# A change to a kernel

A Trainium2 kernel in raw Bass. Each change is traced through the code before it is run; then its result is given, and at the end why.

## The inputs

From the reference program:

~~~python
D_MODEL = 1024
BATCH = 1
SEQ = 128
DEPTH = 2
DEC_BATCH = 1
DEC_SEQ = 512
PAST_LEN = 128
GRID_W = 64
N_BRANCH = 4
BR_W = 256
MLA_H = 4
MLA_NOPE = 64
MLA_ROPE = 32
MLA_V = 64
MLA_Q_LORA = 256
MLA_KV_LORA = 128
GDN_H = 4
GDN_DK = 64
GDN_DV = 64
GDN_CHUNK = 64
SHORT_K = 3
HY_W = 256
HY_BANDS = 16
HY_EMB = 1 + 2 * HY_BANDS
HY_FH = 64
HY_SLOW_DECAY = math.log(1e-2) / 1.5
HY_FAST_DECAY = math.log(1e-2) / 0.3
DA_H = 4
DA_DK = 32
DA_DV = 64
D_FF = 4 * D_MODEL
ROPE_BASE = 10000.0
Q_BLOCK = 128
EPS = 1e-6
IN_SPLITS = (MLA_Q_LORA, MLA_KV_LORA, MLA_ROPE,
             GDN_H * GDN_DK, GDN_H * GDN_DK, GDN_H * GDN_DV, GDN_H * GDN_DV, 2 * GDN_H, 2 * GDN_H,
             3 * HY_W,
             DA_H * 2 * DA_DK, DA_H * 2 * DA_DK, DA_H * DA_DV,
             N_BRANCH * D_MODEL)
kernel_name = 'hybrid_diffusion_prefix_trunk'
~~~

The reference program's inputs, by name, type and shape:

~~~text
x_prompt: float32 [1, 128, 1024]
x_sample: float32 [1, 512, 1024]
cache_mla_ckv: float32 [1, 2, 128, 128]
cache_mla_kpe: float32 [1, 2, 128, 32]
cache_diff_k: float32 [1, 2, 128, 4, 2, 32]
cache_diff_v: float32 [1, 2, 128, 4, 64]
state_gdn: float32 [1, 2, 2, 4, 64, 64]
c: float32 [1, 1024]
c_ctx: float32 [1024]
w_ada: float32 [2, 1024, 6144]
b_ada: float32 [2, 6144]
norm_mix_w: float32 [2, 1024]
norm_mlp_w: float32 [2, 1024]
w_in: float32 [2, 1024, 7088]
mla_q_norm_w: float32 [2, 256]
mla_w_uq: float32 [2, 256, 384]
mla_kv_norm_w: float32 [2, 128]
mla_w_ukv: float32 [2, 128, 512]
gdn_conv_w: float32 [2, 3, 768]
gdn_a_log: float32 [2, 2, 4]
gdn_dt_bias: float32 [2, 2, 4]
gdn_norm_w: float32 [2, 64]
hy_conv_w: float32 [2, 3, 768]
hy_conv_b: float32 [2, 768]
hy_f_w1: float32 [2, 33, 64]
hy_f_b1: float32 [2, 64]
hy_f_w2: float32 [2, 64, 64]
hy_f_b2: float32 [2, 64]
hy_f_w3: float32 [2, 64, 512]
hy_f_freq: float32 [2, 64]
hy_d: float32 [2, 256]
da_lq1: float32 [2, 32]
da_lk1: float32 [2, 32]
da_lq2: float32 [2, 32]
da_lk2: float32 [2, 32]
da_norm_w: float32 [2, 64]
w_branch: float32 [2, 4, 256, 1024]
w_out: float32 [2, 1024, 1024]
mlp_w1: float32 [2, 1024, 4096]
mlp_w2: float32 [2, 4096, 1024]
final_norm_w: float32 [1024]
~~~

## The kernel

This version passes the check below. Parts that the changes do not touch are left out, as marked.

~~~python
import math
from contextlib import ExitStack
import numpy as np
import concourse.bass as bass
from concourse import mybir
F32 = mybir.dt.float32
F32R = mybir.dt.float32r
ALU = mybir.AluOpType
ACT = mybir.ActivationFunctionType
AX = mybir.AxisListType
P = 128
D = 1024
KC = D // P
DEPTH = 2
# ... lines 15 to 24 left out
RING = 4
N_EARLY, N_LATE = 16, 32
LANDING = (0, 6, 11, 14, 16)
N_ADA = N_EARLY + N_LATE
N_WIN, N_GATE, N_OUT = 24, 32, 8
GROUPS = 4
N_GROUP = 2 * KC + N_EARLY // GROUPS
BRANCHES = (1, 2, 0, 3)
N_FLOW = 22
PACK = 4
# ... lines 35 to 37 left out
B_MLP = B_OUT + N_OUT
N_BLOCKS = B_MLP + GROUPS * N_GROUP
PER_SLOT = N_BLOCKS // RING
def mlp_at(q):
    return B_MLP + q + (q + 2) // 4
def early_at(j):
    return B_MLP + 5 * j + 2
W_GATE, W_OUT, W_MLP = N_WIN, N_WIN + N_GATE, N_WIN + N_GATE + N_OUT
# ... lines 46 to 97 left out
    def __init__(self, sem, per_layer, base=0, unit=1):
        self.sem, self.per_layer, self.base, self.unit = sem, per_layer, base, unit
    def nth(self, l, n):
        return self.sem, (l * self.per_layer + (self.base + n)) * self.unit
class Chain:
    def __init__(self, eng, sem, per_layer):
        self.eng, self.sem, self.per_layer, self.n, self.l = eng, sem, per_layer, 0, 0
    def link(self, ins):
        ins.then_inc(self.sem, 1)
        self.n += 1
        self.eng.wait_ge(self.sem, self.l * self.per_layer + self.n)
def trunk(nc, ins, outs, links):
    ctx = ExitStack()
    with ctx:
        def sb(name, shape):
            return ctx.enter_context(nc.sbuf_tensor(name, shape, F32))
        def signal(name, per_layer, base=0, unit=1):
            return Signal(ctx.enter_context(nc.semaphore(name)), per_layer, base, unit)
        def sbr(name, shape):
            return ctx.enter_context(nc.sbuf_tensor(name, shape, F32R))
# ... lines 118 to 136 left out
        with ExitStack() as mixer:
# ... lines 138 to 142 left out
            bout = mixer.enter_context(nc.sbuf_tensor("bout", [P, 4, 2, T], F32))
# ... lines 144 to 158 left out
        psA = ctx.enter_context(nc.psum_tensor("ps_aux", [P, 4, 512], F32))
# ... lines 160 to 162 left out
        def c_(name, rows=slice(0, P)):
            a, w = CON[name]
            return con[rows, a:a + w]
# ... lines 166 to 273 left out
        d_o = d_vf
        d_prob, d_prob2, d_prob_t = Carve(at_mq + 2 * T)(2, T), Carve(at_mk + 2 * KEYS)(2, T), Carve(at_mv)(2, T)
        d_osq = Carve(at_mq)(2, T)
# ... lines 277 to 300 left out
        ring_in = [signal(f"ring_in{j}", PER_SLOT, 1, 16) for j in range(RING)]
        block_done = signal("block_done", N_BLOCKS, RING + N_EARLY)
# ... lines 303 to 410 left out
        do_squared = signal("do_squared_and_root_ready", 2)
# ... lines 412 to 422 left out
        proj_used = signal("proj_used", N_GATE)
# ... lines 424 to 437 left out
        hid_ready = signal("hid_ready", 32)
# ... lines 439 to 543 left out
        def step_places():
            places = []
            for i in range(N_FLOW):
                three = i >= N_FLOW - (3 * U - 2 * N_FLOW)
                places += [5 * i + 2] * three + [5 * i + 4, 5 * i + 5]
            return [0] + places
        PLACES = step_places()
        def gate_behind(w):
            return next(q for q in range(PLACES[3 * w], 5 * N_FLOW) if q % 5 == 4) // 5 + 2
# ... lines 553 to 568 left out
        def held(eng, *event):
            eng.wait_ge(*event)
            eng.nop().then_inc(held_waits.sem, 1)
        block = ctx.enter_context(nc.Block())
        @block.sync
        def _(sp):
            sp.dma_start(cond[:], ins["cond"]).then_inc(cond_in.sem, 16)
            sp.dma_start(con[:, 0:CON_FIRST], ins["const"][:, 0:CON_FIRST]).then_inc(const_in.sem, 16)
            sp.dma_start(x[:], ins["x"]).then_inc(x_in.sem, 16)
            def load(l, place, dram, at, subs, more=0):
                sp.wait_ge(block_done.sem, l * N_BLOCKS + more + (N_EARLY + place + 1))
                src = dram[l, at].rearrange("o p (s m) -> p (o s) m", m=P)
                j = place % RING
                sp.dma_start(ring[:, j, 0:subs, :], src).then_inc(ring_in[j].sem, 16)
            def queries_store(l, s):
                part = (q_high, d_q)[s]
                for r in (2 * s, 2 * s + 1):
                    for g in range(4):
                        sp.dma_start(q_parts[32 * r:32 * r + 32, :, g], part[32 * g:32 * g + 32]).then_inc(parts_out.sem, 16)
            def keys_load(c, a, b, at, g0, g1):
                for r in range(4):
                    dst = z_both.bitcast(F32)[32 * r:32 * r + 32, at:at + (g1 - g0) * (b - a)]
                    src = k_parts[r % 2, 32 * g0:32 * g1, c, a:b].rearrange("(g i) t -> i g t", g=g1 - g0)
                    sp.dma_start(dst.rearrange("p (g t) -> p g t", g=g1 - g0), src).then_inc(keys_in.sem, 16)
            def queries_load(l, n):
                c, tt = divmod(n, NT)
                if n:
                    sp.wait_ge(*queries_in.nth(l, n))
                sp.dma_start(q_stack[n % 2].bitcast(F32), q_parts[:, c, :, tt * P:(tt + 1) * P])\
                    .then_inc(queries_in.sem, 16)
            def stream(l, place, first, n, dram, subs):
                with sp.Fori(0, n // RING) as i:
                    for j in range(RING):
                        load(l, place + j, dram, bass.ds(i * RING + (first + j), 1), subs, i * RING)
            for j in range(RING):
                n, m = LANDING[j], LANDING[j + 1]
                src = ins["w_early"][DEPTH - 1, n:m].rearrange("o p s -> p o s")
                dst = first_weights[:, n * KC:m * KC].rearrange("p (o s) m -> p o (s m)", s=KC)
                sp.dma_start(dst, src).then_inc(ring_in[j].sem, 16)
            for j in range(RING):
                sp.wait_ge(ring_in[j].sem, 16)
                src = ins["w_in"][0, j:j + 1].rearrange("o p (s m) -> p (o s) m", m=P)
                sp.dma_start(ring[:, j, 0:KC, :], src).then_inc(ring_in[j].sem, 16)
            for l in range(DEPTH):
                if l:
                    stream(l, 0, 0, N_WIN, ins["w_in"], KC)
                else:
                    stream(l, RING, RING, N_WIN - RING, ins["w_in"], KC)
                for i in range(N_GATE):
                    load(l, B_GATE + 2 * i, ins["w_gate"], slice(i, i + 1), 10)
                    load(l, B_GATE + 2 * i + 1, ins["w_late"], slice(i, i + 1), KC)
                    if i == 1:
                        sp.wait_ge(*parts_ready.nth(l, 4))
                        for s, part in enumerate((k_high, d_k)):
                            sp.dma_start(k_parts[s], part).then_inc(parts_out.sem, 16)
                    if i in (2, 3):
                        sp.wait_ge(*parts_out.nth(l, 2))
                        queries_store(l, i - 2)
                    if i == 5:
                        sp.wait_ge(*parts_out.nth(l, 18))
                        sp.wait_ge(*dv_ps.nth(l, 3))
# ... lines 630 to 633 left out
                    if i == gate_behind(NT):
                        sp.wait_ge(*s_ps.nth(l, U // 2))
                        sp.wait_ge(*keys_in.nth(l, 8))
                        for g, at in ((0, at_mq), (2, at_mk)):
                            keys_load(1, 0, T, at, g, g + 2)
                    for n in range(2, 2 * NT):
                        if i == gate_behind(U // 2 + n - 2):
                            sp.wait_ge(*s_ps.nth(l, U + 4 * (n - 1)))
                            queries_load(l, n)
                            if n == NT + 1:
                                sp.wait_ge(*keys_in.nth(l, 16))
                                keys_load(1, T, KEYS, 0, 0, 4)
                stream(l, B_OUT, 0, N_OUT, ins["w_out"], KC)
# ... lines 647 to 653 stand in the diff
                sp.dma_start(outs["y"][:, c:c + 2], h[:, c:c + 2]).then_inc(y_out.sem, 16)
            sp.wait_ge(y_out.sem, KC // 2 * 16)
        @block.gpsimd
        def _(pool):
            g = nc.gpsimd
            pool.wait_ge(x_in.sem, 16)
            pool.dma_start(par[:, 0:PAR_FIRST], ins["par"][DEPTH - 1][:, 0:PAR_FIRST]).then_inc(params_in.sem, 16)
            held(pool, block_done.sem, RING + LANDING[-2])
            pool.dma_start(con[:, CON_FIRST:CON_W], ins["const"][:, CON_FIRST:CON_W]).then_inc(const_rest_in.sem, 16)
            pool.dma_start(par[:, PAR_FIRST:PAR_W], ins["par"][DEPTH - 1][:, PAR_FIRST:PAR_W])\
                .then_inc(const_rest_in.sem, 16)
            def low_part(l, n, slot, ready=None):
                pool.wait_ge(*(ready or w_high_in.nth(l, n + 1)))
                step = 2 if l == 0 and n < 2 or W_GATE < n <= W_GATE + N_FLOW else KC
                for k in range(0, KC, step):
                    last = g.tensor_tensor(w_low[:, n % 2, k:k + step], ring[:, slot, k:k + step, :],
                                           w_high[:, n % 2, k:k + step].bitcast(F32), ALU.subtract)
                last.then_inc(w_low_in.sem, 1)
# ... lines 672 to 676 left out
            for l in range(DEPTH):
                held(pool, *residual.nth(l, 0))
                held(pool, *block_done.nth(l, 0))
                pool.dma_start(zf, ins["dft"][0:33, at_z:DFT_W]).then_inc(z_in.sem, 16)
                pool.dma_start(dft[:, 0:at_z], ins["dft"][:, 0:at_z]).then_inc(dft_in.sem, 16)
                for n in range(2):
                    low_part(l, n, n)
                held(pool, *x_scaled.nth(l, KC))
                pool.dma_start(x_kept, x[:]).then_inc(x_out.sem, 16)
                for n in range(2, 8):
                    low_part(l, n, n % RING)
# ... lines 688 to 698 left out
                for n in range(8, 14):
                    low_part(l, n, n % RING)
                pool.wait_ge(const_rest_in.sem, 32)
                pool.wait_ge(*params_in.nth(l, 1))
                def mask(s):
                    pool.wait_ge(*decay_arg.nth(l, s + 1))
                    mk = c_("maskt").rearrange("p (d j) -> p d j", d=2).unsqueeze(2).to_broadcast([P, 2, 4, P])
# ... lines 706 to 753 left out
                low_part(l, 14, 14 % RING)
# ... lines 755 to 760 left out
                low_part(l, 15, 15 % RING)
                store("state", last_state.rearrange("p d q v -> p (d q v)"), scan_done.nth(l, 5), stored)
                low_part(l, 16, 16 % RING)
                low_part(l, 17, 17 % RING)
                for n in range(18, N_WIN):
                    low_part(l, n, n % RING)
# ... lines 767 to 769 left out
                low_part(l, W_GATE, 0)
                store("dv", d_v[:, 5], dv_in.nth(l, 3), stored_kv)
                def gate_part(q):
                    i, c = divmod(q, 5)
                    if c == 2:
                        projection_low(l, i)
                        low_part(l, W_GATE + i + 1, 2 * (i + 1) % RING)
# ... lines 777 to 784 stand in the diff
                        continue
                    held(pool, *merged_ready.nth(l, d + 1))
                    if d:
                        held(pool, *x_back.nth(l, d))
                    pool.dma_start(x[:, d], x_kept[:, d]).then_inc(x_back.sem, 16)
# ... lines 790 to 796 stand in the diff
                    pool.dma_start(par[:], ins["par"][l]).then_inc(params_in.sem, 16)
                    pool.dma_start(con[:, reload], ins["const"][:, reload]).then_inc(params_in.sem, 16)
                held(pool, *mod_ready.nth(l, 2))
                for g_ in range(GROUPS):
                    for j in (*range(0 if g_ else 2 * WHOLE), *range(KC, 2 * KC)):
                        low_part(l, W_MLP + j, mlp_at(j) % RING, block_high(l, g_, j))
# ... lines 803 to 806 left out
        def _(pe):
            mm = nc.tensor.matmul
            def split_part(out, par_, k, w_, x_, first=False, final=False):
                for s in range(2):
                    last = mm(out[:, s, 0:HALF], w_[:, par_, k, :], x_[:, k, s * HALF:(s + 1) * HALF], start=first,
                              stop=final)
                return last
            def split_tile(out, par_, k, x_high, x_low):
                for w_, x_ in ((w_high, x_high), (w_high, x_low), (w_low, x_high)):
                    for s in range(2):
                        last = mm(out[:, s, 0:HALF], w_[:, par_, k, :],
                                  x_[:, k, s * HALF:(s + 1) * HALF], start=k == 0 and x_ is x_high and w_ is w_high,
                                  stop=k == KC - 1 and w_ is w_low)
                return last
            def dense_split(out, par_, x_high, x_low, low_ready, ready=None):
                for k in range(KC):
                    if ready:
                        pe.wait_ge(*ready(k))
                    split_part(out, par_, k, w_high, x_high, k == 0)
                    split_part(out, par_, k, w_high, x_low)
                pe.wait_ge(*low_ready)
                for k in range(KC):
                    last = split_part(out, par_, k, w_low, x_high, False, k == KC - 1)
                last.then_inc(block_done.sem, 1)
            def landed(l, place, turns=0):
                j = place % RING
                pe.wait_ge(ring_in[j].sem, (l * PER_SLOT + turns + (1 + place // RING + 1)) * 16)
            def rows_of(out, tiles, j=0, of=1):
                at = 2 * (PACK - 1 - j)
                for k in range(KC):
# ... lines 837 to 839 left out
            def turn_rows(l, out, n, pack=1, more=0):
                pe.wait_ge(rows_in.sem, l * N_TURN + more + (n + 1))
                mm(out, rows_kept[:, n % 2], c_("sel")[:, 0:2 * pack], start=True, stop=True).then_inc(turned_ps.sem, 1)
            def first_norm_sum():
                pe.wait_ge(squares_in.sem, KC - 1)
                for a, b in SEGS:
                    last = mm(psD[:, 0, a:b], c_("ones"), h[:, KC - 1, a:b], start=True, stop=True)
                last.then_inc(sumsq_done.sem, 1)
            def norm_sum(l, at_end):
                pe.wait_ge(*squares_in.nth(l, (1 + at_end) * (KC - 2)))
                for a, b in SEGS:
                    mm(psD[:, 0, a:b], c_("ones"), h[:, KC - 2, a:b], start=True, stop=False)
                pe.wait_ge(*x_squared.nth(l, (2 + at_end) * KC))
# ... lines 853 to 858 stand in the diff
                pe.wait_ge(*z_in.nth(l, 1))
                out = psA[0:64, 2:4, :].rearrange("p b n -> p (b n)")
                for a, b in SEGS:
                    last = mm(out[:, a:b], p_("w1", slice(0, 33)), zf[:, a:b], start=True, stop=True)
                last.then_inc(filt_ps.sem, 1)
            def first_blocks(l, which):
                n = W_MLP if which else 0
                for kk in range(0, KC, 2):
                    for b in range(2):
                        if kk == 0:
                            if which:
                                pe.wait_ge(*residual.nth(l, 7 + b))
                            pe.wait_ge(*w_low_in.nth(l, n + b + 1))
                        for k in (kk, kk + 1):
                            if b == 0:
                                pe.wait_ge(*h_high_in.nth(l, which * KC + k + 1))
                            split_part(dense_banks(b), b, k, w_high, h_high, k == 0)
                            split_part(dense_banks(b), b, k, w_low, h_high)
                for b in range(2):
                    for k in range(KC):
                        if b == 0:
                            pe.wait_ge(*h_split.nth(l, which * KC + k + 1))
                        if which == 0 and b == 0 and k == 0:
                            filter_first(l)
                        last = split_part(dense_banks(b), b, k, w_high, h_low, False, k == KC - 1)
                    last.then_inc(block_done.sem, 1)
            def win_block(l, n):
                pe.wait_ge(*w_high_in.nth(l, n + 1))
                pe.wait_ge(*dense_out.nth(l, n - 1))
                dense_split(dense_banks(n % 2), n % 2, h_high, h_low, w_low_in.nth(l, n + 1))
            for _ in range(RING):
                pe.nop().then_inc(block_done.sem, 1)
# ... lines 891 to 897 left out
            def gate_inputs(l):
                pe.wait_ge(*ab_rows_in.nth(l, 1))
                for t in range(NT):
                    last = mm(psD[:, 0, t * 16:(t + 1) * 16], ab_rows[:, t * P:(t + 1) * P], c_("pick"),
                              start=True, stop=True)
                last.then_inc(ab_ps.sem, 1)
            def hyena(l):
# ... lines 905 to 937 left out
                def middle(src, at):
                    for e in range(2):
                        for k in range(2):
                            mm(psA[0:1, 3, e * 256:(e + 1) * 256], c_("alt"), src(2 * e + k, e), start=k == 0, stop=k == 1)
                    return mm(psD[0:1, 0, at:at + 256], c_("alt"), src(4, 0), start=True, stop=True)
# ... lines 943 to 954 left out
                for t in range(NT):
                    for c in range(2):
                        c0 = 256 * (t % 2) + t // 2 if t < 4 else tok_cols(t)
                        src = hv[:, c, c0:c0 + 2 * P - 1:2] if t < 4 else hv[:, c, c0:c0 + P]
                        last = nc.tensor.transpose(psA[:, t // 2, (t % 2) * 256 + c * P:(t % 2) * 256 + (c + 1) * P],
                                                   src, c_("ident"))
# ... lines 961 to 974 left out
                for c in range(2):
# ... lines 976 to 979 left out
                    mm(out, ymid[0:1, 2, cols], c_("altrow", slice(0, 1))[:, 0:CTX], start=False, stop=True)
                pe.wait_ge(*yspec_ready.nth(l, 2))
                for c in range(2):
                    cols = slice(c * P, (c + 1) * P)
                    for e, tab in enumerate((ce, ci)):
# ... lines 985 to 988 left out
                        last = mm(out, ymid[0:1, e, cols], c_("altrow", slice(0, 1))[:, 0:256], start=False, stop=True)
                    last.then_inc(hy_ps.sem, 1)
            def gdn(l):
                def length(c):
# ... lines 993 to 998 left out
                    for a, b in ((0, 512), (512, CV)):
                        last = mm(out[:, a:b], c_("blk"), rn[:, c, a:b], start=True, stop=True)
# ... lines 1001 to 1216 left out
                def projection_parts(a, b):
# ... lines 1218 to 1225 left out
                    if b == 3 * KC:
                        last.then_inc(block_done.sem, 1)
# ... lines 1228 to 1328 left out
            def projected(l, i, out):
                pe.wait_ge(*bout_split.nth(l, i // KC + 1))
                pe.wait_ge(*proj_high_in.nth(l, i + 1))
                x_high, x_low = branch_high[i // KC % 2], bout_low[:, BRANCHES[i // KC]]
# ... lines 1333 to 1340 left out
                last.then_inc(block_done.sem, 2)
            def gate_part(l, q):
                i, c = divmod(q, 5)
                if c == 0:
                    landed(l, B_GATE + 2 * i)
                    pe.wait_ge(*w_low_in.nth(l, W_GATE + i + 1))
                    if i:
                        pe.wait_ge(*proj_used.nth(l, i))
# ... lines 1349 to 1360 left out
            def attention(l):
# ... lines 1362 to 1413 left out
                def value_tiles(n):
# ... lines 1415 to 1419 left out
                    for tt in (2 * n, 2 * n + 1):
                        if tt < NT:
                            for c in range(2):
                                last = nc.tensor.transpose(
                                    psA[:, 2 + n % 2, (tt % 2) * 256 + c * P:(tt % 2) * 256 + (c + 1) * P],
                                    d_vf[:, c, tt * P:(tt + 1) * P], c_("ident"))
# ... lines 1426 to 1446 left out
            def mla(l):
# ... lines 1448 to 1451 left out
                for n, chunks in enumerate(((0, 1), (2,))):
                    out = psA[:, 2 * n:2 * n + 2, :].rearrange("p b n -> p (b n)")
                    for c in chunks:
                        for a, b in SEGS:
                            last = mm(out[:, a:b], c_("ones"), m_sq[:, c, a:b], start=c == chunks[0],
# ... lines 1457 to 1462 left out
                for n in range(4):
                    src = (d_q if n < 2 else d_k)[:, n % 2, 0:LAT]
                    mm(psA[:, n, :], c_("rot"), src, start=True, stop=True).then_inc(d_rot_ps.sem, 1)
# ... lines 1466 to 1490 left out
                def rotated(n):
                    src = m_q[64:96, n - 1, 0:LAT] if n else kpe[64:96, 0:LAT]
                    mm(psA[64:96, (n + 3) % 4, :], c_("rot", slice(64, 96))[:, 64:96], src, start=True, stop=True)\
# ... lines 1494 to 1505 left out
            def diff_sum(l):
                pe.wait_ge(*do_squared.nth(l, 1))
                for c in range(2):
                    out = psA[:, 2 * c:2 * c + 2, :].rearrange("p b n -> p (b n)")
                    for a, b in SEGS:
                        last = mm(out[:, a:b], c_("blk"), d_osq[:, c, a:b], start=True, stop=True)
                last.then_inc(do_sum.sem, 1)
            def merge(l):
                pe.wait_ge(*pv_in.nth(l, U))
                for i in range(N_FLOW, N_GATE):
# ... lines 1516 to 1522 stand in the diff
                        split_tile(dense_banks(b), b, k, h_high, h_low)
                    landed(l, B_GATE + 2 * i + 1)
                    rows_of(tail_rows(b), ring[:, (2 * i + 1) % RING]).then_inc(gate_ps.sem, 1)
                    pe.wait_ge(*proj_used.nth(l, i))
                    if i == N_FLOW:
                        pe.wait_ge(*do_squared.nth(l, 2))
                    projected(l, i, aux_banks(b))
                    turn_rows(l, late_at(1 - b, i), i)
            def out_proj(l):
                for m in range(KC):
                    pe.wait_ge(*w_high_in.nth(l, W_OUT + m + 1))
                    if m == 1:
                        pe.wait_ge(*proj_used.nth(l, N_GATE))
                    elif m >= 2:
                        pe.wait_ge(*residual.nth(l, m - 1))
                    dense_split(aux_banks(m % 2), m % 2, z_high, z_low, w_low_in.nth(l, W_OUT + m + 1),
                                (lambda k: merged_ready.nth(l, k + 1)) if m == 0 else None)
            def quadrant_pair(l, p, early=None):
# ... lines 1541 to 1562 left out
                elif is_first(p):
# ... lines 1564 to 1570 left out
                elif is_first(p):
# ... lines 1572 to 1583 left out
                pe.wait_ge(*quadrant_in(l, p, 2))
                product(6, q_q, "S4", *part(1, 1), False)
                pe.wait_ge(*quadrant_in(l, p, 3))
# ... lines 1587 to 1596 stand in the diff
                    early(0)
                    for j in range(2, 2 * WHOLE):
                        pe.wait_ge(*block_high(l, 0, j))
                        pe.wait_ge(*hid_relu.nth(l, j - 1))
                        dense_split(dense_banks(j % 2), j % 2, h_high, h_low, block_low(l, 0, j))
# ... lines 1602 to 1605 left out
                for m in range(KC):
                    pe.wait_ge(*block_high(l, g, KC + m))
                    if m < 2:
                        pe.wait_ge(*(quadrant_in(l, last_pair, 5) if m else relu_in(l, last_pair, 2)))
                    else:
                        pe.wait_ge(*residual.nth(l, KC + g * KC + m - 1))
                    dense_split(dense_banks(m % 2), m % 2, z_high, z_low, block_low(l, g, KC + m),
                                (lambda k: hid_ready.nth(l, g * KC + k + 1)) if m == 0 else None)
                    if m % 4 == 1:
                        early(2 + m // 4)
                    if m % 4 == 2:
                        turn_early(2 + m // 4)
            def mlp(l):
                for g in range(GROUPS):
                    mlp_group(l, g)
            pe.wait_ge(residual.sem, 1)
            for i in range(N_EARLY // RING):
                for j in range(RING):
                    n = i * RING + j
                    if n in LANDING:
                        pe.wait_ge(ring_in[LANDING.index(n)].sem, 16)
                    rows_of(psA[:, i, 0:P], first_weights[:, n * KC:(n + 1) * KC], j, PACK).then_inc(block_done.sem, 1)
# ... lines 1628 to 1630 left out
            for i in range(N_EARLY // RING):
                pe.wait_ge(first_rows_in.sem, i + 2)
                mm(psA[:, 0, 2 * PACK * i:2 * PACK * (i + 1)], first_rows[:, i * P:(i + 1) * P], c_("sel"), start=True,
                   stop=True).then_inc(turned_ps.sem, 1)
            for l in range(DEPTH):
# ... lines 1636 to 1639 left out
                mla(l)
                attention(l)
                merge(l)
# ... lines 1643 to 1651 stand in the diff
            chain = Chain(act, act_chain.sem, links[1])
            def evac(l, n, dst, scale=1.0):
                act.wait_ge(*block_done.nth(l, n + 1))
                a(halves(dst), dense_banks(n % 2)[:, :, 0:HALF], ACT.Copy, scale=scale).then_inc(dense_out.sem, 1)
            def evac_apart(l, n, lat, ctx_):
                act.wait_ge(*block_done.nth(l, n + 1))
# ... lines 1658 to 1669 left out
            def high_part(l, place, n, turns=0, back=2):
                j = place % RING
                act.wait_ge(ring_in[j].sem, (l * PER_SLOT + turns + (1 + place // RING + 1)) * 16)
                act.wait_ge(block_done.sem, l * N_BLOCKS + turns * RING + (RING + N_EARLY + place - back + 1))
                a(w_high[:, n % 2], ring[:, j, 0:KC, :], ACT.Copy).then_inc(w_high_in.sem, 1)
            def projection_high(l, i):
                act.wait_ge(*block_done.nth(l, B_GATE + 2 * i))
# ... lines 1677 to 1680 left out
            def squares(l):
                for c in range(KC):
                    if c + 2 < N_OUT:
# ... lines 1684 to 1688 left out
            def root(l, which):
                act.wait_ge(*sumsq_done.nth(l, which + 1))
                chain.link(a(rs[:], psD[:, 0, 0:T], ACT.Ln, scale=1.0 / D, bias=c_("eps")))
                a(rs[:], rs[:], ACT.Exp, scale=-0.5).then_inc(rstd_ready.sem, 1)
                if which:
                    mlp_high(l, 1, 0)
            def modulate(l, which):
                act.wait_ge(*mod_ready.nth(l, 1 + which))
                normed = h_kept if which else h
                for c in range(KC):
                    act.wait_ge(*x_scaled.nth(l, which * KC + c + 1))
                    chain.link(a(normed[:, c, 0:LAT], normed[:, c, 0:LAT], ACT.Identity, scale=mod_a[:, which, c, 0:1],
                                 bias=mod[:, which * 24 + c, 0:1]))
                    high_of_h(l, which * KC + c, c, normed)
                    if which == 0 and c == 0:
# ... lines 1704 to 1707 left out
            def hyena(l):
# ... lines 1709 to 1717 left out
                for f in range(2):
                    act.wait_ge(*hspec_ps.nth(l, f + 1))
                    a(sums[:, f].rearrange("p c e n -> p c (e n)"), spectrum(f), ACT.Identity, scale=c_("wf")[:, f:f + 1])\
                        .then_inc(sums_in.sem, 1)
                act.wait_ge(*hspec_ps.nth(l, 3))
                a(hspec_c, psA[:, 2, :].rearrange("p (c n) -> p c n", c=2), ACT.Identity, scale=c_("wf")[:, 4:5])\
# ... lines 1724 to 1738 left out
            def gdn(l):
# ... lines 1740 to 1775 left out
                def gate_in(c):
                    act.wait_ge(*block_done.nth(l, 12 + c + 1))
# ... lines 1778 to 1844 left out
                act.wait_ge(*block_done.nth(l, 15))
# ... lines 1846 to 1856 left out
            def length_ln(l, c):
                act.wait_ge(*qk_ps.nth(l, c + 1))
                a(rn[:, c], length_banks(c)[:, 0:CV], ACT.Ln, bias=c_("eps4")).then_inc(qk_ln.sem, 1)
            def gate_part(l, q):
# ... lines 1861 to 1865 left out
                if c == 3:
                    act.wait_ge(*gate_ps.nth(l, i + 1))
                    if i:
                        act.wait_ge(*proj_used.nth(l, i))
                    a(halves(tg_flow), dense_banks(1)[:, :, 0:HALF], ACT.Tanh, scale=0.5).then_inc(gate_act.sem, 1)
            def attention(l):
# ... lines 1872 to 1920 left out
                a(d_osq, d_o, ACT.Square).then_inc(do_squared.sem, 1)
            def diff_root(l):
                act.wait_ge(*do_sum.nth(l, 1))
                src = psA[:, :, :].rearrange("p (c b) n -> p c (b n)", c=2)[:, :, 0:T]
                chain.link(a(d_osq, src, ACT.Ln, scale=1.0 / 64, bias=c_("eps")))
                a(d_osq, d_osq, ACT.Exp, scale=-0.5).then_inc(do_squared.sem, 1)
            def mla(l):
# ... lines 1928 to 1941 left out
                for n, wd in enumerate((256, 128)):
                    act.wait_ge(*mla_sum.nth(l, n + 1))
                    src = psA[:, 2 * n:2 * n + 2, :].rearrange("p b n -> p (b n)")[:, 0:T]
                    chain.link(a(m_rs[:, n], src, ACT.Ln, scale=1.0 / wd, bias=c_("eps")))
# ... lines 1946 to 1968 left out
                high_part(l, B_GATE, W_GATE)
                evac(l, 23, d_vf[:, 1])
            def merge(l):
                act.wait_ge(*stored_kv.nth(l, 2))
                for i in range(N_FLOW, N_GATE):
                    high_part(l, B_GATE + 2 * (i + 1), W_GATE + i + 1, 0, 4)
                    projection_high(l, i)
                    if i == N_FLOW:
                        diff_root(l)
                    act.wait_ge(*gate_ps.nth(l, i + 1))
                    if i >= N_FLOW + 2:
                        act.wait_ge(*proj_used.nth(l, i - 1))
                    a(halves(tg[:, i % 2]), dense_banks(i % 2)[:, :, 0:HALF], ACT.Tanh, scale=0.5).then_inc(gate_act.sem, 1)
# ... lines 1982 to 1988 stand in the diff
            def operand_high(l, p, name):
                if name[0] == "S":
                    act.wait_ge(*summed(l, p, name))
                    src = sum_slot(name)
                else:
                    place = pair_at(p) + (name[1] == "2")
                    act.wait_ge(ring_in[place % RING].sem, (l * PER_SLOT + (1 + place // RING + 1)) * 16)
                    if not is_first(p):
                        act.wait_ge(*product_done(l, p - 1, 5 if name == "A12" else 1))
                    elif p == WHOLE:
# ... lines 1999 to 2009 left out
            def whole_block(l, j):
                act.wait_ge(*whole_at(l, j))
                if j >= 2:
                    act.wait_ge(*hid_ready.nth(l, j - 1))
# ... lines 2014 to 2016 left out
            def first_product(l, p):
                act.wait_ge(*product_done(l, p, 1))
                act.wait_ge(*hid_ready.nth(l, 2 * p - 1))
# ... lines 2020 to 2114 left out
        def _(dve):
# ... lines 2116 to 2122 left out
            def norm(l, which):
                ahead = l == 0 and which == 0
                if not ahead:
                    dve.wait_ge(*rstd_ready.nth(l, which + 1))
# ... lines 2127 to 2132 left out
                for c in range(KC + 1):
                    if c < KC and not ahead:
                        v.tensor_tensor(normed[:, c], x[:, c], rs[:], ALU.mult).then_inc(x_scaled.sem, 1)
                    if c:
                        dve.wait_ge(*x_scaled.nth(l, which * KC + c))
                        v.tensor_scalar(normed[:, c - 1, LAT:T], normed[:, c - 1, LAT:T], mod_a[:, which, c - 1, 1:2],
                                        mod[:, which * 24 + c - 1, 1:2], ALU.mult, ALU.add).then_inc(h_last.sem, 1)
# ... lines 2140 to 2249 left out
            def gdn(l):
# ... lines 2251 to 2524 left out
                v.tensor_tensor(bout[:, 1], oT, osq, ALU.mult).then_inc(gdn_done.sem, 1)
            def gate_part(l, q):
# ... lines 2527 to 2530 left out
                if c == 4:
                    dve.wait_ge(*block_done.nth(l, B_GATE + 2 * i + 2))
# ... lines 2533 to 2539 left out
                    if i < KC:
                        v.scalar_tensor_tensor(out=halves(md), in0=halves(tg_flow), scalar=1.0, in1=flow_out, op0=ALU.add,
                                               op1=ALU.mult).then_inc(proj_used.sem, 1)
                        return
                    v.scalar_tensor_tensor(out=halves(mt), in0=halves(tg_flow), scalar=1.0, in1=flow_out, op0=ALU.add,
                                           op1=ALU.mult).then_inc(proj_used.sem, 1)
            def gate_sum(l, q):
                i, c = divmod(q, 5)
                if c == 4 and i >= KC:
                    dve.wait_ge(*proj_used.nth(l, i + 1))
                    v.tensor_tensor(x[:, i % KC], x[:, i % KC], mt, ALU.add)
            def attention(l):
# ... lines 2552 to 2580 left out
                def take_values(w):
                    n_maps, hh, tt = FU[2 * w]
                    dve.wait_ge(*pv_ps.nth(l, w + 1))
                    o = bout[:, 0] if n_maps == 1 else d_o
# ... lines 2585 to 2593 left out
                for w in range(U):
# ... lines 2595 to 2613 left out
                    if w == U // 2 - 1:
                        dve.wait_ge(*pv_in.nth(l, U // 2))
                        split_branch(2)
# ... lines 2617 to 2625 stand in the diff
                v.tensor_tensor(bout_low[:, b], bout[:, b], branch_high[n % 2].bitcast(F32), ALU.subtract)\
                    .then_inc(bout_split.sem, 1)
            def rope(dst, src, ps, c, s, tmp):
# ... lines 2629 to 2631 left out
            def mla(l):
                dve.wait_ge(*gdn_done.nth(l, 1))
                split_branch(0)
# ... lines 2635 to 2652 left out
                cos, sin = c_("cos"), c_("sin")
# ... lines 2654 to 2658 left out
                cos, sin = c_("cos", slice(64, 96)), c_("sin", slice(64, 96))
# ... lines 2660 to 2664 left out
                split_branch(1)
# ... lines 2666 to 2675 left out
            def merge(l):
                for i in range(N_FLOW, N_GATE):
# ... lines 2678 to 2680 left out
                    dve.wait_ge(*block_done.nth(l, B_GATE + 2 * i + 2))
                    ps = aux_banks(b)[:, :, 0:HALF]
                    v.scalar_tensor_tensor(out=halves(mt), in0=halves(tg[:, b]), scalar=1.0, in1=ps, op0=ALU.add, op1=ALU.mult)\
# ... lines 2684 to 2689 stand in the diff
                    v.tensor_tensor(z_low[:, d], x[:, d], z_high[:, d].bitcast(F32), ALU.subtract)\
                        .then_inc(merged_ready.sem, 1)
                dve.wait_ge(*turned_ps.nth(l, N_LATE))
                TAIL = (N_GATE - N_FLOW) // 2
                for b, i0, n, step in ((1, 0, N_FLOW, 1), (1, N_FLOW, TAIL, 2), (0, N_FLOW + 1, TAIL, 2)):
# ... lines 2695 to 2709 left out
            def out_proj(l):
                for m in range(KC):
                    if m >= 2:
                        sum_squares(l, m - 1, 0)
                    dve.wait_ge(*block_done.nth(l, B_OUT + m + 1))
# ... lines 2715 to 2729 left out
            def hidden_low(l, b):
                dve.wait_ge(*hid_high.nth(l, b + 1))
                v.tensor_tensor(z_low[:, b % KC], hid_sq[:, b % 2], z_high[:, b % KC].bitcast(F32), ALU.subtract)\
                    .then_inc(hid_ready.sem, 1)
            def weight_sum(l, p, name):
# ... lines 2735 to 2737 left out
                if name == "S1":
                    for place in (pair_at(p), pair_at(p) + 1):
                        dve.wait_ge(ring_in[place % RING].sem, (l * PER_SLOT + (1 + place // RING + 1)) * 16)
# ... lines 2741 to 2744 left out
                elif name == "S4":
# ... lines 2746 to 2748 left out
            def operand_low(l, p, name):
# ... lines 2750 to 2752 left out
                    dve.wait_ge(*summed(l, p, "S4"))
                if name == "A22":
                    dve.wait_ge(*block_done.nth(l, pair_at(p)))
                src = sum_slot(name) if name[0] == "S" else raw_quadrant(p, name)
                ins = v.tensor_tensor(low, src, high.bitcast(F32), ALU.subtract)
                if name == "A22":
                    ins.then_inc(block_done.sem, 2)
                else:
                    ins.then_inc(op_low_in.sem, 1)
            def quadrant_pair(l, p):
                upper, lower = hid_sq[:, 0], hid_sq[:, 1]
                more = (p + 1) % GROUP_PAIRS
                def prepare(*names):
# ... lines 2766 to 2775 left out
                dve.wait_ge(*hid_ready.nth(l, 2 * p))
# ... lines 2777 to 2799 left out
            def mlp_group(l, g, at_end):
                def keep_early(j):
                    dve.wait_ge(block_done.sem,
                                l * N_BLOCKS + g * N_GROUP + (RING + N_EARLY + early_at(j) + 1))
# ... lines 2804 to 2827 left out
                for m in range(KC):
# ... lines 2829 to 2834 left out
                        for n in FIRST_LOWS[0:4]:
                            operand_low(l, following, n)
                        weight_sum(l, following, "S4")
                        operand_low(l, following, "S2")
# ... lines 2839 to 2845 stand in the diff
                    operand_low(l, following, "S4")
            v.memset(cond_pad[:], 0.0)
            v.memset(stage[:], 0.0)
# ... lines 2849 to 2852 left out
            v.tensor_scalar(cond_pad[:, :, 2 * PACK - 2:2 * PACK], cond_t[:], 0.5, None, ALU.mult).then_inc(residual.sem, 1)
# ... lines 2854 to 2858 left out
            for i in range(N_EARLY // RING):
                dve.wait_ge(block_done.sem, RING + (i + 1) * RING)
# ... lines 2861 to 2889 left out
SPEC = {"const": (P, CON_W), "x": (P, KC, T), "cond": (P, KC, 2), "w_early": (DEPTH, N_EARLY, P, KC * P), "w_late": (DEPTH, N_LATE, P, KC * P),
        "w_in": (DEPTH, N_WIN, P, KC * P), "w_gate": (DEPTH, N_GATE, P, 10 * P), "w_out": (DEPTH, N_OUT, P, KC * P),
# ... lines 2892 to 2894 left out
def constants():
# ... lines 2896 to 2902 left out
    put(con, CON, "ones", np.ones((P, P)))
# ... lines 2904 to 3028 left out
def build(nc):
    ins = {k: nc.dram_tensor(f"in_{k}", s, F32, kind="ExternalInput").ap() for k, s in SPEC.items()}
# ... lines 3031 to 3046 left out
~~~

## The check

Each version is built for the chip and then run in the instruction-level simulator with its race detector on. The run must end, and the outputs must be finite and agree with the reference within bounds. A version can fail by a data race, a semaphore race, a deadlock, NaN or inf, wrong values, a read of memory that it has not written, or a refusal by the build. The simulator fills memory that was never written with NaN and refuses most reads of bytes that still belong to an earlier tile.

## Change 1, to the kernel above

~~~diff
--- before.py
+++ after.py
@@ -647,7 +647,10 @@
                 with sp.Fori(0, GROUPS) as g:
                     for q in range(2 * KC):
                         load(l, mlp_at(q), ins["w_mlp"], bass.ds(g * (2 * KC) + q, 1), KC, g * N_GROUP)
-                        if q % 4 == 1:
+                        if q % 4 == 1 and l + 1 == DEPTH:
+                            sp.wait_ge(block_done.sem, l * N_BLOCKS + g * N_GROUP + (N_EARLY + early_at(q // 4) + 1))
+                            sp.nop().then_inc(ring_in[early_at(q // 4) % RING].sem, 16)
+                        elif q % 4 == 1:
                             load(l, early_at(q // 4), ins["w_early"], bass.ds(g * RING + q // 4, 1), KC, g * N_GROUP)
             for c in range(0, KC, 2):
                 sp.wait_ge(*x_scaled.nth(DEPTH, c + 2))
@@ -777,8 +780,7 @@
                 for q in range(5 * N_FLOW):
                     gate_part(q)
                 for i in range(N_FLOW, N_GATE):
-                    if i + 1 < N_GATE:
-                        low_part(l, W_GATE + i + 1, 2 * (i + 1) % RING)
+                    low_part(l, W_GATE + i + 1, 2 * (i + 1) % RING)
                     projection_low(l, i)
                     d = i - (N_GATE - KC)
                     if d < 0:
@@ -790,7 +792,7 @@
                     if d + 1 == KC:
                         held(pool, *stored.nth(l, 3))
                         held(pool, *stored_kv.nth(l, 2))
-                for m in range(N_OUT):
+                for m in range(1, N_OUT):
                     low_part(l, W_OUT + m, m % RING)
                 def next_parameters():
                     held(pool, *product_done(l, PAIRS - 1, 7))
@@ -853,6 +855,9 @@
                 for a, b in SEGS:
                     last = mm(psD[:, 0, a:b], c_("ones"), h[:, KC - 1, a:b], start=False, stop=True)
                 last.then_inc(sumsq_done.sem, 1)
+            def stay_busy():
+                for _ in range(31):
+                    mm(psA[:, 2, 0:P], c_("ones"), c_("ones"), start=True, stop=True)
             def filter_first(l):
                 pe.wait_ge(const_rest_in.sem, 32)
                 pe.wait_ge(*params_in.nth(l, 1))
@@ -1516,7 +1521,7 @@
                     b = i % 2
                     landed(l, B_GATE + 2 * i)
                     pe.wait_ge(*w_low_in.nth(l, W_GATE + i + 1))
-                    pe.wait_ge(*proj_used.nth(l, i if i == N_FLOW + 1 else i - 1))
+                    pe.wait_ge(*proj_used.nth(l, i - 1))
                     for k in range(KC):
                         if i == N_FLOW and k == KC // 2:
                             diff_sum(l)
@@ -1587,10 +1592,13 @@
                 product(7, q_r, "A22", *total(4), False)
             def mlp_group(l, g):
                 def early(j):
+                    if l + 1 == DEPTH:
+                        pe.nop().then_inc(block_done.sem, 1)
+                        return
                     landed(l, early_at(j), g * (N_GROUP // RING))
                     rows_of(psA[:, 1, 0:P], ring[:, early_at(j) % RING], j, PACK).then_inc(block_done.sem, 1)
                 def turn_early(j):
-                    if j == PACK - 1:
+                    if j == PACK - 1 and l + 1 < DEPTH:
                         turn_rows(l, psA[:, 0, bass.ds(g * (2 * PACK), 2 * PACK)], N_LATE, PACK, g)
                 if g == 0:
                     first_blocks(l, 1)
@@ -1643,9 +1651,12 @@
                 out_proj(l)
                 pe.wait_ge(*mod_ready.nth(l, 2))
                 norm_sum(l, 0)
+                stay_busy()
                 mlp(l)
                 pe.wait_ge(*residual.nth(l, 39))
                 norm_sum(l, 1)
+                if l + 1 < DEPTH:
+                    stay_busy()
         @block.scalar
         def _(act):
             a = nc.scalar.activation
@@ -1982,7 +1993,7 @@
             def mlp_high(l, q, g):
                 if q in (KC, KC + 1):
                     act.wait_ge(*product_done(l, (g + 1) * GROUP_PAIRS - 1, 7 if q > KC else 5))
-                    back = 1
+                    back = q - KC + 1
                 else:
                     back = 2 if q < 2 else mlp_at(q) - mlp_at(q - 2)
                 high_part(l, mlp_at(q), W_MLP + q, g * (N_GROUP // RING), back)
@@ -2617,9 +2628,6 @@
                     gate_sum(l, PLACES[3 * w + 3] - 1)
                 dve.wait_ge(*do_squared.nth(l, 1))
                 link(v.tensor_scalar(d_o, d_o, p_("danw"), p_("lamc")[:, 1:2], ALU.mult, ALU.mult))
-                dve.wait_ge(*do_squared.nth(l, 2))
-                link(v.tensor_tensor(bout[:, 3], d_o, d_osq, ALU.mult))
-                split_branch(3)
             def split_branch(n):
                 b = BRANCHES[n]
                 link(v.tensor_copy(branch_high[n % 2], bout[:, b]))
@@ -2684,6 +2692,10 @@
                         .then_inc(proj_used.sem, 1)
                     dve.wait_ge(*proj_used.nth(l, i + 1))
                     link(v.tensor_tensor(x[:, d], x[:, d], mt, ALU.add))
+                    if i == N_FLOW:
+                        dve.wait_ge(*do_squared.nth(l, 2))
+                        link(v.tensor_tensor(bout[:, 3], d_o, d_osq, ALU.mult))
+                        split_branch(3)
                     if i < N_GATE - KC:
                         continue
                     link(v.tensor_copy(z_high[:, d], x[:, d]))
@@ -2839,7 +2851,7 @@
                     dve.wait_ge(*second_at(l, g, m))
                     dve.wait_ge(*residual.nth(l, g * KC + m + 1))
                     add_residual(x[:, m], dense_banks(m % 2), mod[:, 40 + m]).then_inc(residual.sem, 1)
-                    if m == 5:
+                    if m == 5 and l + 1 < DEPTH:
                         keep_early(PACK - 1)
                 if not at_end:
                     operand_low(l, following, "A22")
~~~

### Trace

1. The hunks in order.
 - SP: in the last layer the `w_early` load becomes a wait on `block_done` plus a nop adding 16 to `ring_in[...]`.
 - Pool: `low_part` for block W_OUT+0 moves into merge at i = 31, and the output loop starts at m = 1.
 - PE: new `stay_busy`, 31 matmuls into psA bank 2.
 - PE merge: at i = 23 the wait is `proj_used` i-1 rather than i.
 - PE mlp: last-layer `early` is a nop adding 1 to `block_done`; `turn_early` is skipped there.
 - PE main loop: `stay_busy` follows both norm sums, the second only if another layer follows.
 - ACT: `back` for q = KC+1 goes from 1 to 2.
 - DVE: the branch 3 product and `split_branch(3)` move from attention to merge at i = 22.
 - DVE: `keep_early(PACK - 1)` is skipped in the last layer.

2. SP nop. Does the ring count still hold? Take group 0, j = 0: place B_MLP+2. The new wait value, `l * N_BLOCKS + g * N_GROUP + (N_EARLY + place + 1)`, is the one `load` used. It means the block four places back is consumed, and its consumer waited for its DMA. The nop adds the 16 that DMA would have added. The next load in that slot, place+4, is issued after the nop on the same SP stream, so its 16 comes on top. A consumer of place+4 waits for a total including both, and no partial DMA count can stand in for the nop. This closes.

3. PE nop on `block_done`. The total per group stays 20, since every `early(j)` still adds 1. Order is the sharper question: `dense_split` ends with `last.then_inc(block_done.sem, 1)`, and at m = 1 and m = 5 `early(2 + m // 4)` comes straight after. The Trainium skill (PSUM page) states that a sequencer nop's increment can fire while the preceding matmul is in flight. On that reading the count could reach the m = 1 value through the nop.
 - Next block's use: the wait for q = 11 in `high_part` has place B_MLP+14, and `mlp_at(11) - mlp_at(9)` = 14-11 = 3, so it needs block 11 done by count. If the nop counted first, w_high[1] could be released too soon. SP's load of place 15 also relies on that count.
 - Both increments come from one engine in program order. Whether the check models the nop as overtaking the matmul is not shown by the code. This remains a possible semaphore race, not a certain one.

4. Removed last-layer early results. Does anything still need them? `turn_rows` in the mlp runs only if j == 3 and l+1 < DEPTH, so its `rows_in` wait disappears along with `keep_early(3)`. The DVE helper is called for j = 3 alone; its visible wait is on `block_done`, which the nops would satisfy. It would read psA bank 1, which earlier matmuls wrote, so the bytes are not unwritten. The line of `keep_early` after its wait, and any last-layer wait on `turned_ps` other than the one in DVE's merge, are left out. `w_early[DEPTH - 1]` is what supplies layer 0 at the start, so the last layer's early blocks are wrap-around work that no later layer takes. The printed lines show no remaining consumer.

5. Pool, block W_OUT+0. n = 24+32 = 56, slot 2*32 % 4 = 0, half 0, equal to the old `low_part(l, W_OUT + 0, 0)`. ACT already issues `high_part(l, B_GATE + 64, 56, 0, 4)` at i = 31. Its wait needs place B_OUT-4, and `projected` adds 2 per block, so `projected(30)` has finished. That follows gate block 30, n = 54, the previous reader of w_low[:, 0]. Can Pool stall? `low_part(56)` needs `projected(30)`, whose `projection_low(30)` Pool issued one trip before. PE at i = 31 waits for n = 55, also already issued. No cycle, and `w_low_in` counts stay 56, 57 and on.

6. `stay_busy`. Operands are fp32 "ones", [128,128], output 128 columns in one bank: legal. Which reader of psA bank 2 might be active? `out_proj` uses the aux banks; `norm_sum(l, 0)` waits `x_squared` for all chunks, which follows the DVE residual add that reads the last aux output. The second call follows residual 39 and `norm_sum(l, 1)`, behind all second products, which in turn need the hidden values taken from PSUM. Later PE writes there follow in PE order: the skill says matmuls start and complete in program order. The early rows sit in banks 0 and 1. This closes on the printed lines.

7. PE merge wait. At i = 23 the target is `dense_banks(1)`. In the flow every gate uses `dense_banks(1)`, and the last, i = 21, is read by ACT's tanh into `tg_flow`. DVE consumes `tg_flow` before adding `proj_used` 22. The new wait for i = 23 is exactly 22, so that read is over. At i = 22 `dense_banks(0)` was used, with its own buffer `tg[:, 0]`. `projected(23)` still waits `proj_used` 23. At i = 24 the wait is 23, after tanh 22. The late-row addresses are left out, but `turn_rows` writes them from the same engine.

8. Moved branch 3. `do_squared` 2 comes from ACT's `diff_root` at i = 22, which waits `do_sum`, produced by PE inside block 22 at k = 4. PE also waits `do_squared` 2 before `projected(22)` overwrites psA. DVE at i = 22 first waits for `projected(22)`, so the value is already there. Who needs the split? `bout_split` i // 8 + 1: i = 22 and 23 need 3, i = 24 needs 4. PE's `projected(24)` therefore waits for the moved split, but nothing DVE does at i = 22 waits for it.
 - `d_osq` lies at at_mq, an offset also used in z_both. DVE writes `z_high` only from i = 24, behind a linked read at 22. branch_high[1] last served i = 8..15. Link count per layer is unchanged. It closes.

9. ACT `back`. q = 8 sits at B_MLP+10, q = 9 at B_MLP+11. With back 2 the wait is for B_MLP+9, the last paired block (q = 7). The other half of w_high belongs to q = 8. `product_done(..., 7)` stands in front of the copy into w_high[1], so the last pair's operands there are spent. The old wait on q = 8 protected nothing in that half.

10. Weighing. No certain fault follows from the printed lines. The riskiest new access is the PE nop's `block_done` increment beside an unfinished matmul; it keeps program order and total, yet the nop rule leaves a semaphore race possible. Next comes any hidden last-layer wait for early rows. The bank 2 writes are closed by `x_squared` and residual 39, the relaxed gate by `proj_used` 22. The forecast is a pass, with the nop as the main doubt.

Verdict before the run: it passes the check (chance of passing: 64 in 100).

### Result

The version failed with a semaphore race.

~~~text
SemaphoreRace: SP (I-31530) waits for semaphore $108 block_done >= 293, which can be met by PE (I-20186) (incremented it to 293) and also by PE (I-20203) (incremented it to 295): on hardware the wait may pass after either.
~~~

## Trying a fix

Step 3's doubt is the fault, met at `early(0)` in layer 1: I-20186 ends block 96, I-20203 is the nop behind block 97's 16 matmuls, and SP's 293 guards place 100. The increment needs an in-order matmul; one cure inside `early` covers every call.

~~~diff
--- before.py
+++ after.py
@@ -1593,8 +1593,8 @@
             def mlp_group(l, g):
                 def early(j):
+                    landed(l, early_at(j), g * (N_GROUP // RING))
                     if l + 1 == DEPTH:
-                        pe.nop().then_inc(block_done.sem, 1)
+                        mm(psA[:, 1, 0:P], c_("ones"), c_("ones"), start=True, stop=True).then_inc(block_done.sem, 1)
                         return
-                    landed(l, early_at(j), g * (N_GROUP // RING))
                     rows_of(psA[:, 1, 0:P], ring[:, early_at(j) % RING], j, PACK).then_inc(block_done.sem, 1)
                 def turn_early(j):
~~~

One matmul into the bytes that the early rows used completes after every earlier matmul, so its increment follows those that SP counted. The wait in `landed` restores the former ordering and is met by SP's nop; totals stay the same. The skipped loads and row turns stay skipped. The main risk is a left-out DVE line that waits for `turned_ps` in the last layer, which the first message could have hidden. Chance of passing: 83 in 100.

The patched version passed the check.

The pass confirms that an increment hung on a matmul closes the race, though the patched version was not run on a chip. The patch cures the fault; the `w_early` loads and row turns stay dropped. The increment did not strictly need a matmul: a drain instruction, which waits until the engine is idle, could have carried it too. Any read of psA bank 1 by the left-out body of `keep_early` is not shown, but change 1 skips its call in the last layer, and the new matmul runs only there. It gives up the bare nop: each last-layer `early` call costs a matmul, and PE again waits in `landed` for SP's nop. No run tested any hunk alone.

## Why change 1 failed

The Trainium skill (PSUM page) gives the deciding rule: a nop's increment can fire while earlier matmuls are in flight. Before the change `rows_of(...).then_inc` hung on a matmul, and matmuls complete in order.

A chip may be exposed too. The reported SP wait probably does no damage, because block 96's matmuls read `w_high` and `w_low` and not the ring, but `high_part` for q = 11 relies on the count after m = 1, and its copy could let Pool rewrite `w_low[:, 1]` under unfinished matmuls. The line that calls `mlp_high` for q = 11 is left out, so this exposure is inferred.

The trace in hindsight. Step 3 cited the deciding rule and described the hazard at m = 1, then stopped at "Whether the check models the nop as overtaking the matmul is not shown by the code." Step 10 turned that into a pass.

Step 3 also examined only the `early(2 + m // 4)` calls. `early(0)`, printed directly after the first blocks in `mlp_group`, comes earlier, and the wait of the q = 3 load is the one to compute there.

Step 3's sentence "Both increments come from one engine in program order" holds for the order of issue, but the rule denies that a nop's increment waits for earlier matmuls to complete, and step 10 repeated it as "it keeps program order and total". The patched version keeps the SP nop of step 2, the `stay_busy` calls and the other changed waits.

To carry over. When a change moves a semaphore increment from an engine instruction to a nop, treat that increment as unordered with the completion of the engine's earlier instructions, unless a wait or a drain in front of the nop covers them, and compute which waits it could satisfy early. A wait is safe where the increment is ordered after that wait, or after the increments that the wait counts.
